# A change to a kernel

A Trainium2 kernel in raw Bass. Each change is traced through the code before it is run; then its result is given, and at the end why.

## The inputs

From the reference program:

~~~python
D_MODEL = 1024
BATCH = 1
SEQ = 256
DEPTH = 1
CHUNK = 64
PLE_DIM = 256
RMS_EPS = 1e-6
LN_EPS = 1e-5
SGU_HEADS = 8
SGU_HEAD_DIM = 128
SGU_WIDTH = SGU_HEADS * SGU_HEAD_DIM
SGU_LEN = 128
SSM_HEADS = 16
SSM_HEAD_DIM = 64
SSM_INNER = SSM_HEADS * SSM_HEAD_DIM
SSM_GROUPS = 4
SSM_STATE = 128
SSM_CONV = 4
SSD_CHUNK = 128
SSM_CONV_DIM = SSM_INNER + 2 * SSM_GROUPS * SSM_STATE
N_EXPERTS = 32
TOP_K = 4
D_FF_EXPERT = 1024
SWIGLU_LIMIT = 7.0
SWIGLU_ALPHA = 1.702
MOE_BLOCK = 256
OFF_U = 0
OFF_V = OFF_U + SGU_WIDTH
OFF_Z = OFF_V + SGU_WIDTH
OFF_XBC = OFF_Z + SSM_INNER
OFF_DT = OFF_XBC + SSM_CONV_DIM
OFF_GA = OFF_DT + SSM_HEADS
OFF_GB = OFF_GA + D_MODEL
IN_PROJ_DIM = OFF_GB + D_MODEL
kernel_name = "hybrid_sgu_ssd_moe_streaming_block"
_drawn_inputs = setup_inputs
def setup_inputs(seed: int = 0) -> dict:
    key = jax.random.key(seed)
    ks = iter(jax.random.split(key, 40))
    def nrm(shape, scale):
        return jax.random.normal(next(ks), shape, jnp.float32) * scale
    def gain(shape):
        return 1.0 + nrm(shape, 0.05)
    L = DEPTH
    dt0 = jnp.exp(jax.random.uniform(next(ks), (L, SSM_HEADS), jnp.float32)
                  * (math.log(0.1) - math.log(0.001)) + math.log(0.001))
    dt_bias = dt0 + jnp.log(-jnp.expm1(-dt0))
    a_log = jnp.log(jax.random.uniform(next(ks), (L, SSM_HEADS), jnp.float32, 1.0, 16.0))
    return {
        "x": nrm((BATCH, SEQ, D_MODEL), 1.0),
        "p": nrm((L, BATCH, SEQ, PLE_DIM), 1.0),
        "mix_norm": gain((L, D_MODEL)),
        "w_in": nrm((L, D_MODEL, IN_PROJ_DIM), D_MODEL ** -0.5),
        "sgu_ln_g": gain((L, SGU_WIDTH)),
        "sgu_ln_b": nrm((L, SGU_WIDTH), 0.02),
        "sgu_w": nrm((L, SGU_HEADS, SGU_LEN, SGU_LEN), SGU_LEN ** -0.5),
        "sgu_b": 1.0 + nrm((L, SGU_HEADS, SGU_LEN), 0.1),
        "conv_w": nrm((L, SSM_CONV, SSM_CONV_DIM), SSM_CONV ** -0.5),
        "conv_b": nrm((L, SSM_CONV_DIM), 0.02),
        "dt_bias": dt_bias,
        "a_log": a_log,
        "d_skip": 1.0 + nrm((L, SSM_HEADS), 0.1),
        "ssm_norm": gain((L, SSM_INNER)),
        "w_branch_a": nrm((L, SGU_WIDTH, D_MODEL), SGU_WIDTH ** -0.5),
        "w_branch_b": nrm((L, SSM_INNER, D_MODEL), SSM_INNER ** -0.5),
        "w_out": nrm((L, D_MODEL, D_MODEL), D_MODEL ** -0.5),
        "ffn_norm": gain((L, D_MODEL)),
        "w_router": nrm((L, D_MODEL, N_EXPERTS), D_MODEL ** -0.5),
        "b_router": nrm((L, N_EXPERTS), 0.01),
        "w1": nrm((L, N_EXPERTS, D_MODEL, 2 * D_FF_EXPERT), D_MODEL ** -0.5),
        "b1": nrm((L, N_EXPERTS, 2 * D_FF_EXPERT), 0.01),
        "w2": nrm((L, N_EXPERTS, D_FF_EXPERT, D_MODEL), D_FF_EXPERT ** -0.5),
        "b2": nrm((L, N_EXPERTS, D_MODEL), 0.01),
        "ple_norm": gain((L, D_MODEL)),
        "w_ple_gate": nrm((L, D_MODEL, D_MODEL), D_MODEL ** -0.5),
        "w_ple_proj": nrm((L, PLE_DIM, D_MODEL), PLE_DIM ** -0.5),
        "final_norm": gain((D_MODEL,)),
    }
def setup_inputs(seed=0):
    import zlib
    import numpy as np
    out = dict(_drawn_inputs(seed))
    spreads = {}
    factors = {'sgu_ln_b': 3.396, 'b1': 8.0, 'b2': 8.0, 'ple_norm': 7.762}
    for name, (base, spread) in spreads.items():
        noise = np.random.default_rng([zlib.crc32(name.encode()), seed]).standard_normal(out[name].shape)
        drawn = base * np.exp(spread * noise) if base else spread * noise
        out[name] = __import__('jax').numpy.asarray(drawn.astype(out[name].dtype))
    for name, factor in factors.items():
        out[name] = (out[name] * factor).astype(out[name].dtype)
    return out
~~~

## The kernel

This version passes the check below. Parts that the changes do not touch are left out, as marked.

~~~python
from contextlib import ExitStack
import concourse.bass as bass
from concourse import mybir
FP32 = mybir.dt.float32
FP32R = mybir.dt.float32r
I32 = mybir.dt.int32
ALU = mybir.AluOpType
ACT = mybir.ActivationFunctionType
AX = mybir.AxisListType
P = 128
D = 1024
TOKENS = 256
TT = TOKENS // P
KT = D // P
W = 512
HALVES = D // W
CHUNK = 64
SGU_HEADS = 8
HEADS = 16
# ... lines 20 to 23 left out
CONV_TILES = 16
TAPS = 4
B0, C0 = 8, 12
PLE = 256
E = 32
TOPK = 4
F = 1024
LIMIT = 7.0
ALPHA = 1.702
RMS_EPS = 1e-6
LN_EPS = 1e-5
BIG = 3.0e38
OFF_U, OFF_V, OFF_Z, OFF_XBC = 0, D, 2 * D, 3 * D
OFF_DT = OFF_XBC + CONV_TILES * P
OFF_GA = OFF_DT + HEADS
OFF_GB = OFF_GA + D
SLOTS = 64
OVF = TOKENS * TOPK // SLOTS
RW1, RW2 = 2, 4
W1C, W2C = KT // RW1, KT // RW2
NCH = W1C + W2C
# ... lines 45 to 51 stand in the diff
WEIGHTS += [(n, b, kh) for n in NATURAL for b in range(2) for kh in range(2)]
HALF_OF = {name: i for i, name in enumerate(WEIGHTS)}
NB = 4
FIRST_WA = HALF_OF["wa", 0, 0]
SPLIT = HALF_OF["pg", 0, 0]
def unit_order():
    two = [(a, b) for a in range(TT) for b in range(2)]
    nat = lambda n: [(n, b, t) for b in range(HALVES) for t in range(TT)]
# ... lines 60 to 83 left out
BANKS = 8
ROWS = {"ple": 0, "sgu_b": 8, "conv_b": 16, "conv_w": 32, "ffn": 32 + TAPS * CONV_TILES}
NROWS = ROWS["ffn"] + KT
XBC_HALVES = 8
def build(nc, x_in, p_in, mix_norm, w_in, sgu_ln_g, sgu_ln_b, sgu_w, sgu_b, conv_w, conv_b, dt_bias,
# ... lines 89 to 91 left out
    with ctx:
        def sb(name, shape, dt=FP32):
            return ctx.enter_context(nc.sbuf_tensor(name, shape, dt))
        def sem(name):
            return ctx.enter_context(nc.semaphore(name))
        def alias(name, at, shape, dt=FP32R):
            with ExitStack() as inner:
                if at:
                    inner.enter_context(nc.sbuf_tensor(f"below_{name}", [P, at // 4], FP32))
                return inner.enter_context(nc.sbuf_tensor(name, shape, dt))
        X_AT, HT_AT = 0, TT * D * 4
        BLK_AT = HT_AT + KT * TOKENS * 4
        RING_AT = BLK_AT + NB * HALF * 4
        CHUNK_BYTES = 2 * F * 4
        XBC_AT = RING_AT + RING * CHUNK_BYTES
        GB_AT = XBC_AT + CONV_TILES * TOKENS * 4 + 4 * TT * D * 4
        esel = alias("esel", XBC_AT + 3712 * 4, [P, P])
        b1_pair = alias("b1_pair", GB_AT + D * 4, [P, D])
        a_hi = alias("a_hi", X_AT, [P, KT, TOKENS])
        a_lo = alias("a_lo", HT_AT, [P, KT, TOKENS])
        b_hi = alias("b_hi", RING_AT + 6 * CHUNK_BYTES, [P, KT, TOKENS])
        b_lo = alias("b_lo", RING_AT + 7 * CHUNK_BYTES, [P, KT, TOKENS])
# ... lines 114 to 119 stand in the diff
        hT = sb("hT", [P, KT, TOKENS])
        blk = sb("blk", [P, NB, HALF])
        wring = sb("wring", [P, RING, 2 * F])
        xbcT = sb("xbcT", [P, CONV_TILES, TOKENS])
        vz = sb("vz", [P, 2, TT * D])
        u = sb("u", [P, TT, D])
        ga = sb("ga", [P, TT, D])
        gb = sb("gb", [P, TT, D])
        ident = sb("ident", [P, P])
        upper = sb("upper", [P, P])
        strict = sb("strict", [P, P])
        ones = sb("ones", [P, P])
# ... lines 132 to 135 left out
        paramT = sb("paramT", [P, NROWS])
        wr = sb("wr", [P, KT, E])
        br = sb("br", [P, E])
        dtb = sb("dtb", [P, HEADS])
        alog = sb("alog", [P, HEADS])
        dskip = sb("dskip", [P, HEADS])
        ssq = sb("ssq", [P, TT])
        rstd = sb("rstd", [P, TT])
# ... lines 144 to 149 stand in the diff
        dtx = sb("dtx", [P, 6, TT, HEADS])
        dt = sb("dt", [P, TT, HEADS])
        adt = sb("adt", [P, TT, HEADS])
        acs = sb("acs", [P, TT, 2, HEADS])
        edec = sb("edec", [P, TT, 2, HEADS])
        n_extra = sb("n_extra", [1, 1], I32)
        ids = sb("ids", [1, OVF], I32)
# ... lines 157 to 173 left out
        ln_g, ln_b = chunk(10, 0, D), chunk(10, D, D)
        sgu_nat = chunk(11, 0, D).rearrange("p (g s) -> p g s", g=SGU_HEADS)
        sgu_wT = chunk(11, D, D).rearrange("p (g s) -> p g s", g=SGU_HEADS)
        def flat(t):
            return t[:, :, :].rearrange("p a b -> p (a b)")
# ... lines 179 to 185 stand in the diff
        p_nat = xc[:, 2560:3072].rearrange("p (t n) -> p t n", t=TT)
        ssm_gain = xc[:, 3072:4096].rearrange("p (g n) -> p g n", g=GROUPS)
        mix_row = z[0:1, 0, :]
        fnorm = slots[7][:, 0:D]
# ... lines 190 to 192 left out
        xn = ga
# ... lines 194 to 196 left out
        y_sb = xc[:, 2560:3072]
        sel = xc[:, 3072:3200].rearrange("p (t s) -> p t s", t=TT)
        selg = xc[:, 3200:3456].rearrange("p (t s) -> p t s", t=TT)
        selgT = xc[:, 3456:3712].rearrange("p (t s) -> p t s", t=TT)
# ... lines 201 to 203 left out
        def table(at, n, rows=P):
# ... lines 205 to 224 left out
        banks = [ctx.enter_context(nc.psum_tensor(f"bank{i}", [P, W], FP32)) for i in range(BANKS)]
        ACC = [[banks[t * 2 + dh] for dh in range(2)] for t in range(TT)]
# ... lines 227 to 248 left out
        fnorm_loaded = sem("fnorm_loaded")
        pg_loaded = [sem(f"pg_loaded{i}") for i in range(4)]
        ovf_loaded = [sem(f"ovf_loaded{i}") for i in range(NCH)]
        b1_high = sem("b1_high")
        b1_low = sem("b1_low")
        wpp_loaded = sem("wpp_loaded")
# ... lines 255 to 267 stand in the diff
        sig_done = sem("sig_done")
        dt_neg = sem("dt_neg")
        dt_exp = sem("dt_exp")
        dt_one = sem("dt_one")
# ... lines 272 to 297 left out
        loaded = [sem(f"loaded{i}") for i in range(NSLOT)]
        chunk_used = sem("chunk_used")
# ... lines 300 to 310 left out
        selT_filled = sem("selT_filled")
        selT_done = sem("selT_done")
        loop_step = sem("loop_step")
        ovf_mm = sem("ovf_mm")
# ... lines 315 to 327 stand in the diff
        def wait_filled(eng, name):
            i = UNIT[name]
            eng.wait_ge(filled[i % BANKS], i // BANKS + 1)
        def wait_empty(eng, name):
# ... lines 332 to 344 left out
        def weights_used(eng, i):
            kind, b, part = WEIGHTS[i]
            if kind == "xbc":
                wait_filled(eng, (kind, b, part))
# ... lines 349 to 360 left out
        def seg4(ap):
            return ap.rearrange("p (a b) -> p a b", b=P)
# ... lines 363 to 366 left out
        def _(sp):
            def load_half(i):
                kind, b, part = WEIGHTS[i]
                if kind == "xbc":
                    at = OFF_XBC + (2 * b + part) * TOKENS
                    src = w_in[0, :, at:at + TOKENS]
                else:
                    src, off = {"v": (w_in, OFF_V), "u": (w_in, OFF_U), "z": (w_in, OFF_Z), "ga": (w_in, OFF_GA),
                                "gb": (w_in, OFF_GB), "wa": (w_branch_a, 0), "wb": (w_branch_b, 0), "wo": (w_out, 0),
                                "pg": (w_ple_gate, 0)}[kind]
                    src = src[0, part * W:(part + 1) * W, off + b * W:off + (b + 1) * W]
                src = src.rearrange("(k p) n -> p k n", p=P)
                dst = blk[:, i % NB, :].rearrange("p (k n) -> p k n", k=src.shape[1])
                sp.dma_start(dst, src).then_inc(blk_loaded[i % NB], 16)
            def load(dst, src, done):
                sp.dma_start(dst, src).then_inc(done, 16)
# ... lines 383 to 412 left out
            def load_chunk(g):
                sp.dma_start(slots[g % NSLOT], chunk_src(g // NCH, g % NCH)).then_inc(loaded[g % NSLOT], 16)
            for i in range(NB, SPLIT):
                weights_used(sp, i - NB)
                load_half(i)
                if i == HALF_OF["gb", 0, 0]:
                    wait_filled(sp, ("yo", 1))
# ... lines 420 to 423 left out
                if i == FIRST_WA + NB + 1:
                    sp.wait_ge(y_done, TT)
                    load_chunk(2)
                if i == HALF_OF["wb", 0, 0]:
                    sp.wait_ge(yssq_done, TT)
                    load(wpp, w_ple_proj[0].rearrange("(k p) n -> p k n", p=P), wpp_loaded)
                if i == HALF_OF["wb", 1, 0]:
                    wait_filled(sp, ("ybT", 1, 1))
# ... lines 432 to 434 left out
            sp.wait_ge(merged, 4)
# ... lines 436 to 438 left out
            wait_filled(sp, ("wo", 0, 1))
            load_chunk(4)
            load_chunk(5)
            sp.wait_ge(b1_low, 2)
            load(b2_all, b2[0], b2_loaded)
            wait_filled(sp, ("wo", 1, 1))
            for g in range(6, NSLOT):
                load_chunk(g)
            for g in range(NSLOT, 2 * NCH):
                sp.wait_ge(chunk_used, g - NSLOT + 1)
                load_chunk(g)
            with sp.Fori(0, (E - 2) // GROUP) as i:
                for r in range(GROUP):
                    for c in range(NCH):
                        g = NCH * (2 + r) + c
# ... lines 454 to 459 stand in the diff
                sp.wait_ge(ovf_dve, 5)
# ... lines 461 to 477 stand in the diff
        def _(pool):
            nc.gpsimd.memset(ident[:], 0.0)
            nc.gpsimd.memset(upper[:], 1.0)
            nc.gpsimd.memset(strict[:], 1.0)
            nc.gpsimd.memset(ones[:], 1.0)
            nc.gpsimd.iota(slot_id[:].rearrange("p (a s) -> p a s", a=2), pattern=[[0, 2], [1, SLOTS]], base=0,
# ... lines 484 to 493 left out
            def subtract(dst, raw, hi, done):
                nc.gpsimd.tensor_tensor(dst, raw, hi.bitcast(FP32), ALU.subtract).then_inc(done, 1)
# ... lines 496 to 505 left out
            for i, r in enumerate((1, 3)):
                if i:
                    pool.wait_ge(b1_low, i)
                part = slice(r * E, (r + 1) * E)
                subtract(b1_pair[part, :], b1_raw[part, :], b1_pair[part, :], b1_low)
        @block.tensor
        def _(pe):
            mm = nc.tensor.matmul
            def transposes(name, parts):
                wait_empty(pe, name)
                bank = bank_of(name)
# ... lines 517 to 526 left out
            def three(out, lhs, rhs, start, stop):
                mm(out, lhs[1], rhs[0], start=start, stop=False)
                mm(out, lhs[0], rhs[0], start=False, stop=False)
                return mm(out, lhs[0], rhs[1], start=False, stop=stop)
            def natural(kind, hi, lo, blocks=range(HALVES), between=None):
                for b in blocks:
                    for t in range(TT):
                        wait_empty(pe, (kind, b, t))
                    for kh in range(2):
                        i = HALF_OF[kind, b, kh]
                        pe.wait_ge(nat_low, i - XBC_HALVES + 1)
                        for t in range(TT):
                            for kk in range(4):
                                k = 4 * kh + kk
                                cols = slice(t * P, (t + 1) * P)
# ... lines 542 to 560 left out
            for b in range(4):
                for j in range(2):
# ... lines 563 to 565 left out
                    for c in range(2):
                        col = lambda ap, k: ap[:, k * TOKENS + c * P:k * TOKENS + (c + 1) * P]
                        to = bank_of(name)[:, c * TOKENS:(c + 1) * TOKENS]
# ... lines 569 to 585 left out
            for t in range(TT):
                for k in range(KT):
                    cols, heads = slice(t * P, (t + 1) * P), slice(k * HEADS, (k + 1) * HEADS)
# ... lines 589 to 730 left out
            mm(rank[:, 2 * E:3 * E], ones[:], mask[:, 1, :], start=False, stop=True,
               skip_group_check=True).then_inc(full(name), 1)
# ... lines 733 to 739 left out
            def scatter(wait):
                wait()
                for t in range(TT):
                    for dh in range(2):
                        last = mm(ACC[t][dh][:, :], selgT[dh * SLOTS:(dh + 1) * SLOTS, t, :],
                                  y_sb[dh * SLOTS:(dh + 1) * SLOTS, :], start=False, stop=True, skip_group_check=True)
                return last
# ... lines 747 to 755 left out
            def expert(j, at, arrived, first=False, last_one=False):
# ... lines 757 to 770 left out
                for g, bank in enumerate((GLU, LIN)):
                    last = mm(bank[:, :], esel[:, :], b1_pair[:, g * W:(g + 1) * W], start=False, stop=True,
                              skip_group_check=True)
# ... lines 774 to 821 left out
            def first_ready():
                pe.wait_ge(sel_done, 1)
                pe.wait_ge(xp_done, 2 * HALVES)
# ... lines 825 to 833 left out
            with pe.If(n > 0):
# ... lines 835 to 839 left out
                mm(TB[0:E, 1:2], upper[0:E, 0:E], ecnt[:, 1:2], start=True, stop=True).then_inc(ovf_mm, 1)
# ... lines 841 to 849 left out
                for r in range(4):
                    mm(TB[r * E:(r + 1) * E, 480:480 + OVF], ident[0:E, 0:E], onehot[0:E, E:E + OVF], start=True, stop=True)
                mm(TB[0:1, 448:448 + OVF], row_id[:], onehot[0:E, E:E + OVF], start=True, stop=True).then_inc(ovf_mm, 1)
                pe.wait_ge(ovf_dve, 5)
                pe.wait_ge(y_copied, E)
                gather(lambda: pe.wait_ge(sel_done, E + 1))
                with pe.Fori(0, n) as q:
# ... lines 857 to 881 stand in the diff
            def split(i, parts=range(2)):
                act.wait_ge(blk_loaded[i % NB], 16 * (i // NB + 1))
                if i < XBC_HALVES:
                    for c in parts:
# ... lines 886 to 904 stand in the diff
                for c in range(2):
                    ct = 4 * b + 2 * j + c
                    wcol = ROWS["conv_w"] + (TAPS - 1) * CONV_TILES + ct
                    last = fn(xbcT[:, ct, :], bank_of(name)[:, c * TOKENS:(c + 1) * TOKENS], ACT.Identity,
                              bias=paramT[:, ROWS["conv_b"] + ct:ROWS["conv_b"] + ct + 1], scale=paramT[:, wcol:wcol + 1])
                last.then_inc(tap_done, 1)
            def conv_sigmoid(b, j):
                act.wait_ge(conv_done, 2 * b + j + 1)
                ct = 4 * b + 2 * j
                fn(bank_of(("xbc", b, j))[:, :], xbcT[:, ct:ct + 2, :].rearrange("p c t -> p (c t)"),
                   ACT.Sigmoid).then_inc(sig_done, 1)
            def high_parts(kind, dst):
                for t in range(TT):
                    for h in range(2):
                        name = (kind, t, h)
                        wait_filled(act, name)
                        fn(dst[:, 4 * h:4 * h + 4, t * P:(t + 1) * P], seg4(bank_of(name)[:, :]),
                           ACT.Copy).then_inc(act_high, 1)
            split(0, [0])
            act.wait_ge(xn_done, 2 * TT)
# ... lines 925 to 930 left out
            fn(wdt_hi[:], wdt.rearrange("p k h -> p (k h)"), ACT.Copy).then_inc(wdt_high, 1)
# ... lines 932 to 941 left out
            fn(dtx[:, 2], dtx[:, 1], ACT.Exp).then_inc(dt_exp, 1)
            fn(alog[:], alog[:], ACT.Exp)
            act.wait_ge(dt_one, 1)
            fn(dtx[:, 4], dtx[:, 3], ACT.Ln).then_inc(dt_ln, 1)
# ... lines 946 to 976 left out
            for b in range(HALVES):
# ... lines 978 to 981 left out
                for t in range(TT):
                    wait_filled(act, ("z", b, t))
                    fn(z[:, t, b * W:(b + 1) * W], bank_of(("z", b, t))[:, :], ACT.Sigmoid).then_inc(zsig_done, 1)
# ... lines 985 to 987 left out
            for t in range(TT):
                act.wait_ge(y_done, t + 1)
                for g in range(GROUPS):
                    last = fn(xbcT[:, t * GROUPS + g, :], z[:, t, g * GDIM:(g + 1) * GDIM], ACT.Square,
                              accum_out=yssq[:, t, g:g + 1])
                last.then_inc(yssq_done, 1)
            act.wait_ge(yms_done, 1)
            fn(yssq[:], yssq[:], ACT.Sqrt).then_inc(yrstd_done, 1)
            for b in range(HALVES):
                if b:
                    split_ahead("ga", b)
                for t in range(TT):
                    name = ("ga", b, t)
                    wait_filled(act, name)
                    fn(ga[:, t, b * W:(b + 1) * W], bank_of(name)[:, :], ACT.Sigmoid).then_inc(empty(name), 1)
# ... lines 1003 to 1018 left out
            fn(b1_pair[:, :], b1_raw, ACT.Copy).then_inc(b1_high, 1)
            fn(table_out[:, 0:1], ones[:, 0:1], ACT.Sqrt)
            wait_taken(act, *all_of("mT"))
            for b in range(HALVES):
                for t in range(TT):
                    wait_taken(act, ("wo", b, t))
                    half = x[:, t, b * W:(b + 1) * W]
# ... lines 1026 to 1035 stand in the diff
                last = fn(ex[:, t, :], lg[:, t, 0:E], ACT.Exp, bias=ngm[:, t:t + 1])
# ... lines 1037 to 1060 stand in the diff
            cp = nc.vector.tensor_copy
            steps = [0]
            def link(ins):
# ... lines 1064 to 1082 stand in the diff
            def low_parts(kind, hi, lo, n):
                for t in range(TT):
                    for h in range(2):
                        n += 1
                        dve.wait_ge(act_high, n)
                        cols = (slice(None), slice(4 * h, 4 * h + 4), slice(t * P, (t + 1) * P))
                        name = (kind, t, h)
                        tt(lo[cols], seg4(bank_of(name)[:, :]), hi[cols].bitcast(FP32),
                           ALU.subtract).then_inc(empty(name), 1)
            def weight_low(*halves):
# ... lines 1093 to 1099 stand in the diff
                    cols = slice(h * W, (h + 1) * W)
                    stt(v[:, t, cols], x[:, t, cols], rstd[:, t:t + 1], banks[6 + h][:, :], ALU.mult,
                        ALU.mult).then_inc(xn_done, 1)
            low_parts("xT", a_hi, a_lo, 0)
            wait_filled(dve, ("param",))
            cp(paramT[:], bank_of(("param",))[:, 0:NROWS]).then_inc(empty(("param",)), 1)
# ... lines 1106 to 1118 left out
            def conv_silu(b, j, n):
# ... lines 1120 to 1123 left out
                tt(both, both, bank_of(name)[:, :], ALU.mult).then_inc(empty(name), 1)
# ... lines 1125 to 1212 left out
            for c in range(TT):
                for h in range(2):
                    name = ("mix", c, h)
                    wait_filled(dve, name)
                    for i in range(4):
                        g = 4 * h + i
                        r = ROWS["sgu_b"] + g
                        cols = u[:, c, g * P:(g + 1) * P]
# ... lines 1221 to 1243 left out
            for i, name in enumerate(all_of("z")):
# ... lines 1245 to 1248 left out
                cols = z[:, t, b * W:(b + 1) * W]
                tt(cols, cols, bank_of(name)[:, :], ALU.mult).then_inc(empty(name), 1)
            wait_taken(dve, *all_of("z"))
            def y_take(c, hf):
                name = ("yd", c, hf)
                cols = xs[:, c, hf * W:(hf + 1) * W]
# ... lines 1255 to 1283 left out
            def gate_a(b):
                for t in range(TT):
                    name = ("wa", b, t)
                    cols = ga[:, t, b * W:(b + 1) * W]
                    wait_filled(dve, name)
                    tt(cols, cols, bank_of(name)[:, :], ALU.mult).then_inc(empty(name), 1)
# ... lines 1290 to 1295 left out
            for name in all_of("wb"):
# ... lines 1297 to 1299 left out
                cols = slice(b * W, (b + 1) * W)
                wait_filled(dve, name)
                tt(gb[:, t, cols], gb[:, t, cols], bank_of(name)[:, :], ALU.mult).then_inc(empty(name), 1)
                wait_taken(dve, name)
                tt(ga[:, t, cols], ga[:, t, cols], gb[:, t, cols], ALU.add).then_inc(merged, 1)
# ... lines 1305 to 1307 left out
            def residual(b, t):
                name = ("wo", b, t)
                cols = x[:, t, b * W:(b + 1) * W]
                wait_filled(dve, name)
                tt(cols, cols, bank_of(name)[:, :], ALU.add).then_inc(empty(name), 1)
            def residual_T(t, h):
                name = ("fT", t, h)
                wait_filled(dve, name)
                cp(hT[:, 4 * h:4 * h + 4, t * P:(t + 1) * P], seg4(bank_of(name)[:, :])).then_inc(empty(name), 1)
            for h in range(2):
                for t in range(TT):
# ... lines 1319 to 1331 stand in the diff
            nc.vector.memset(lg[:, :, E:E + 4], BIG)
            nc.vector.memset(rep[:, :, TOPK:8], BIG)
            wait_taken(dve, name)
            for t in range(TT):
                last = nc.vector.max(top[:, t, :], lg[:, t, 0:E])
            link(last)
            ts(ngm, top[:, :, 0], -1.0, None, ALU.mult).then_inc(neg_max, 1)
            link(cp(rep[:, :, 0:TOPK], top[:, :, 0:TOPK]))
# ... lines 1340 to 1342 left out
            tt(mask, lg2[:, :, 0:E], lg[:, :, 0:E], ALU.not_equal).then_inc(mask_done, 1)
# ... lines 1344 to 1348 left out
            tt(gj[:, :, 0:E], ex, gsum.unsqueeze(2).to_broadcast([P, TT, E]), ALU.mult).then_inc(gate_done, 1)
# ... lines 1350 to 1360 left out
            def take_gathered():
                tt(xgT, YB[:, :].rearrange("p (k s) -> p k s", k=KT),
                   fgain[:, :].unsqueeze(2).to_broadcast([P, KT, SLOTS]), ALU.mult).then_inc(xg_done, 1)
            select(0)
            dve.wait_ge(gateT_filled, 1)
            cp(gateT, TB[0:E, 0:TOKENS]).then_inc(gateT_done, 1)
# ... lines 1367 to 1378 left out
            def expert(j, last_one=False):
                if not last_one:
                    select(j + 1)
                ts(esel[:, :], halves[:], onehot[:, bass.ds(j, 1)], None, ALU.mult)
                for t in range(TT):
                    last = ts(selg[:, t, :], slot_id[:], rj[:, t, bass.ds(j, 1)], gj[:, t, bass.ds(j, 1)],
                              ALU.is_equal, ALU.mult)
                last.then_inc(aux_done, 1)
                dve.wait_ge(hid_filled, j + 1)
                ts(g_sb, GLU[:, :], LIMIT, None, ALU.min).then_inc(g_done, 1)
                ts(lin_sb, LIN[:, :], LIMIT, -LIMIT, ALU.min, ALU.max).then_inc(loop_step, 1)
                dve.wait_ge(loop_step, 2 * j + 1)
                stt(act_sb, lin_sb, 1.0, g_sb, ALU.add, ALU.mult).then_inc(loop_step, 1)
                dve.wait_ge(loop_step, 2 * j + 2)
                dve.wait_ge(msig_done, j + 1)
                tt(act_p.rearrange("s (k p) -> s p k", k=RW2), act_sb.rearrange("s (p k) -> s p k", k=RW2),
                   sig_sb.rearrange("s (p k) -> s p k", k=RW2), ALU.mult).then_inc(actv_done, 1)
                if not last_one:
                    dve.wait_ge(gathered, j + 2)
                    take_gathered()
                dve.wait_ge(actT_filled, j + 1)
                cp(actT, TB[:, :]).then_inc(actT_done, 1)
                dve.wait_ge(selT_filled, j + 1)
                cp(selgT.rearrange("p t s -> p (t s)"), (GLU if last_one else TB)[:, 0:TT * P]).then_inc(selT_done, 1)
# ... lines 1403 to 1408 stand in the diff
                olink(cp(ecnt[:, 0:1], TB[0:E, 0:1]))
                olink(ts(ecnt[:, 1:2], ecnt[:, 0:1], float(SLOTS), None, ALU.is_gt))
                olink(stt(ecnt[:, 1:2], ecnt[:, 0:1], 2.0 * SLOTS, ecnt[:, 1:2], ALU.is_gt, ALU.add))
                stt(ecnt[:, 1:2], ecnt[:, 0:1], 3.0 * SLOTS, ecnt[:, 1:2], ALU.is_gt, ALU.add).then_inc(ovf_dve, 1)
# ... lines 1413 to 1415 left out
                olink(tt(estart, ecnt[:, 2:3], ecnt[:, 1:2], ALU.subtract))
                olink(ts(ecnt[:, 3:4], estart, float(SLOTS), None, ALU.mult))
                olink(ts(ohtmp, slot_id[0:E, 0:OVF], estart, None, ALU.is_ge))
                stt(onehot[0:E, E:E + OVF], slot_id[0:E, 0:OVF], ecnt[:, 2:3], ohtmp, ALU.is_lt, ALU.mult).then_inc(ovf_dve, 1)
                ts(rankT, TB[0:E, P:P + TOKENS], ecnt[:, 3:4], None, ALU.add).then_inc(ovf_dve, 1)
# ... lines 1421 to 1427 left out
                cp(ids[:], TB[0:1, 448:448 + OVF]).then_inc(ovf_dve, 1)
                dve.wait_ge(ovf_dve, 5)
                select(E)
                dve.wait_ge(gathered, E + 1)
# ... lines 1432 to 1461 stand in the diff
_OUTS = [((1, TOKENS, D), "float32")]
def kernel(**inputs):
    import numpy as _np
# ... lines 1465 to 1479 left out
~~~

## The check

Each version is built for the chip and then run in the instruction-level simulator with its race detector on. The run must end, and the outputs must be finite and agree with the reference within bounds. A version can fail by a data race, a semaphore race, a deadlock, NaN or inf, wrong values, a read of memory that it has not written, or a refusal by the build. The simulator fills memory that was never written with NaN and refuses most reads of bytes that still belong to an earlier tile.

## Change 1, to the kernel above

~~~diff
--- before.py
+++ after.py
@@ -45,7 +45,7 @@
 RING = 2 * NCH
 NSLOT = 9
 GROUP = 3
-OVF_SLOTS = (0, 1, 2, 5, 6, 8)
+OVF_SLOTS = (0, 1, 2, 8, 0, 1)
 HALF = KT * TOKENS
 NATURAL = ("v", "u", "z", "ga", "gb", "wa", "wb", "wo", "pg")
 WEIGHTS = [("xbc", b, j) for b in range(4) for j in range(2)]
@@ -114,6 +114,9 @@
         blk_hi1 = alias("blk_hi1", RING_AT, [P, NB, HALF])
         blk_hi2 = alias("blk_hi2", RING_AT + 8 * CHUNK_BYTES, [P, NB, HALF])
         blk_lo = alias("blk_lo", BLK_AT, [P, NB, HALF])
+        pg_hi = [alias("pg_hi0", BLK_AT, [P, KT * W]), alias("pg_hi1", RING_AT + 10 * CHUNK_BYTES, [P, KT * W])]
+        pg_lo = [alias("pg_lo0", XBC_AT + CONV_TILES * TOKENS * 4, [P, KT * W]),
+                 alias("pg_lo1", RING_AT + 8 * CHUNK_BYTES, [P, KT * W])]
         wdt_hi = alias("wdt_hi", RING_AT + 4 * CHUNK_BYTES + 1792 * 4, [P, KT * HEADS])
         wdt_lo = alias("wdt_lo", RING_AT + 4 * CHUNK_BYTES + 1920 * 4, [P, KT * HEADS])
         x = sb("x", [P, TT, D])
@@ -144,6 +147,13 @@
         rstd1 = sb("rstd1", [P, TT])
         table_out = sb("table_out", [P, 8])
         ssq1 = sb("ssq1", [P, TT, HALVES])
+        part1 = sb("part1", [P, TT])
+        ssq2 = sb("ssq2", [P, TT, HALVES])
+        rstd2 = sb("rstd2", [P, TT])
+        ssq3 = sb("ssq3", [P, TT, 3])
+        part3 = sb("part3", [P, TT])
+        rstd3 = sb("rstd3", [P, TT])
+        eps = sb("eps", [P, 1])
         vstat = sb("vstat", [P, TT, 2, 6])
         vmean = sb("vmean", [P, TT, 2])
         yssq = sb("yssq", [P, TT, GROUPS])
@@ -179,7 +189,8 @@
         yproj = u
         xc = flat(xbcT)
         wpp = xc[:, 0:TT * D].rearrange("p (k n) -> p k n", k=PLE // P)
-        junk = xc[:, 0:TT * D].rearrange("p (t n) -> p t n", t=TT)
+        sg = xc[:, 0:TT * D].rearrange("p (t n) -> p t n", t=TT)
+        sq_junk = xc[:, 2 * D:2 * D + W]
         x1_junk = xc[:, 3072:3072 + W]
         pg = [slots[3], slots[4]]
         pT = xc[:, 2048:2560].rearrange("p (k t) -> p k t", k=PLE // P)
@@ -255,13 +266,13 @@
         p_loaded = sem("p_loaded")
         consts = sem("consts")
         ssq_done = sem("ssq_done")
-        ms_done = sem("ms_done")
-        rstd_done = sem("rstd_done")
+        eps_set = sem("eps_set")
+        root_done = sem("root_done")
         xn_done = sem("xn_done")
         wr_scaled = sem("wr_scaled")
         x1_sq = sem("x1_sq")
-        x1_ms = sem("x1_ms")
-        x1_rstd = sem("x1_rstd")
+        x1_part = sem("x1_part")
+        x1_root = sem("x1_root")
         xp_done = sem("xp_done")
         tap_done = sem("tap_done")
         conv_done = sem("conv_done")
@@ -315,13 +326,26 @@
         ovf_step = sem("ovf_step")
         ovf_dve = sem("ovf_dve")
         acc_done = sem("acc_done")
+        pg_high = sem("pg_high")
+        pg_low = sem("pg_low")
         x2_done = sem("x2_done")
-        x3_done = sem("x3_done")
         tail_filled = sem("tail_filled")
-        tail_hT = sem("tail_hT")
+        tail_high = sem("tail_high")
+        tail_low = sem("tail_low")
+        x2_sq = sem("x2_sq")
+        x2_sum = sem("x2_sum")
+        x2_root = sem("x2_root")
+        x2_rstd = sem("x2_rstd")
         tail_gate = sem("tail_gate")
         tail_sig = sem("tail_sig")
+        x3_done = sem("x3_done")
+        x3_sq = sem("x3_sq")
+        x3_part = sem("x3_part")
+        x3_root = sem("x3_root")
+        x3_rstd = sem("x3_rstd")
+        spread_done = sem("spread_done")
         out_ready = sem("out_ready")
+        half_ready = sem("half_ready")
         stored = sem("stored")
         def bank_of(name):
             return banks[UNIT[name] % BANKS]
@@ -454,6 +478,13 @@
                         slot = g % NSLOT
                         sp.wait_ge(chunk_used, NCH * GROUP * i + (g - NSLOT + 1))
                         sp.dma_start(slots[slot], chunk_src(GROUP * i + (2 + r), c)).then_inc(loaded[slot], 16)
+            for b in range(HALVES):
+                sp.wait_ge(chunk_used, NCH * E - NSLOT + b + 1)
+                for kh in range(2):
+                    src = w_ple_gate[0, kh * W:(kh + 1) * W, b * W:(b + 1) * W].rearrange("(k p) n -> p k n", p=P)
+                    load(pg[b][:, kh * HALF:(kh + 1) * HALF].rearrange("p (k n) -> p k n", n=W), src, pg_loaded[2 * b + kh])
+            sp.wait_ge(chunk_used, NCH * E - NSLOT + 5)
+            load(fnorm, final_norm.partition_broadcast(P), fnorm_loaded)
             sp.wait_ge(extra_done, 1)
             n = sp.value_load(n_extra[0:1, 0:1], min_val=0, max_val=OVF - 1)
             with sp.If(n > 0):
@@ -461,17 +492,12 @@
                 with sp.Fori(0, n) as q:
                     e = sp.value_load(ids[0:1, bass.ds(q, 1)], min_val=0, max_val=E - 1)
                     for c in range(NCH):
-                        sp.wait_ge(chunk_used, NCH * q + NCH * E)
+                        sp.wait_ge(chunk_used, NCH * q + (NCH * E + max(0, c - 3)))
                         sp.dma_start(slots[OVF_SLOTS[c]], chunk_src(e, c)).then_inc(ovf_loaded[c], 16)
-            for b in range(HALVES):
-                sp.wait_ge(chunk_used, NCH * E - NSLOT + b + 1)
-                for kh in range(2):
-                    src = w_ple_gate[0, kh * W:(kh + 1) * W, b * W:(b + 1) * W].rearrange("(k p) n -> p k n", p=P)
-                    load(pg[b][:, kh * HALF:(kh + 1) * HALF].rearrange("p (k n) -> p k n", n=W), src, pg_loaded[2 * b + kh])
-            sp.wait_ge(chunk_used, NCH * E - NSLOT + 5)
-            load(fnorm, final_norm.partition_broadcast(P), fnorm_loaded)
             for t in range(TT):
                 sp.wait_ge(out_ready, t + 1)
+                if t:
+                    sp.wait_ge(half_ready, 1)
                 sp.dma_start(out[0, t * P:(t + 1) * P, :], xn[:, t, :]).then_inc(stored, 16)
             sp.wait_ge(stored, 16 * TT)
         @block.gpsimd
@@ -857,25 +883,38 @@
                     expert(q + E, lambda c: slots[OVF_SLOTS[c]], lambda c: pe.wait_ge(ovf_loaded[c], 16 * q + 16))
             pe.wait_ge(y_copied, n + E)
             pe.wait_ge(selT_done, n + E)
-            scatter(lambda: None).then_inc(acc_done, 1)
-            for t in range(TT):
-                pe.wait_ge(xn_done, 2 * TT + t + 1)
-                for h in range(2):
+            for t in range(TT):
+                for dh in range(2):
+                    last = mm(ACC[t][dh][:, :], selgT[dh * SLOTS:(dh + 1) * SLOTS, t, :],
+                              y_sb[dh * SLOTS:(dh + 1) * SLOTS, :], start=False, stop=True, skip_group_check=True)
+                last.then_inc(acc_done, 1)
+            for h in range(2):
+                for t in range(TT):
+                    pe.wait_ge(x2_done, TT * h + t + 1)
                     for i in range(4):
-                        last = nc.tensor.transpose(banks[4 + 2 * t + h][:, i * P:(i + 1) * P],
-                                                   xn[:, t, (4 * h + i) * P:(4 * h + i + 1) * P], ident[:])
+                        last = nc.tensor.transpose(banks[4 + TT * h + t][:, i * P:(i + 1) * P],
+                                                   x[:, t, (4 * h + i) * P:(4 * h + i + 1) * P], ident[:])
                     last.then_inc(tail_filled, 1)
-            pe.wait_ge(tail_hT, 4)
-            for b in range(HALVES):
-                for kh in range(2):
-                    pe.wait_ge(pg_loaded[2 * b + kh], 16)
-                    for t in range(TT):
-                        for kk in range(4):
-                            k = 4 * kh + kk
-                            last = mm(banks[2 * b + t][:, :], hT[:, k, t * P:(t + 1) * P],
-                                      pg[b][:, k * W:(k + 1) * W], start=(k == 0), stop=(k == KT - 1))
-                        if kh == 1:
-                            last.then_inc(tail_gate, 1)
+            def gate(b, t, kh, to, at=0, n=W):
+                pe.wait_ge(pg_low, 2 * b + kh + 1)
+                pe.wait_ge(tail_low, TT * kh + t + 1)
+                for k in range(4 * kh, 4 * kh + 4):
+                    cols, tokens = slice(k * W + at, k * W + at + n), slice(t * P, (t + 1) * P)
+                    last = three(to[:, 0:n], (b_hi[:, k, tokens], b_lo[:, k, tokens]),
+                                 (pg_hi[b][:, cols], pg_lo[b][:, cols]), k == 0, k == KT - 1)
+                return last
+            for kh in range(2):
+                for t in range(TT):
+                    pe.wait_ge(x2_done, 3 if t else 1)
+                    last = gate(0, t, kh, banks[t])
+                    if kh:
+                        last.then_inc(tail_gate, 1)
+            pe.wait_ge(x2_done, 2 * TT)
+            gate(1, 0, 0, banks[2])
+            gate(1, 0, 1, banks[2]).then_inc(tail_gate, 1)
+            for at, to in ((0, banks[3]), (W // 2, banks[4])):
+                gate(1, 1, 0, to, at, W // 2)
+                gate(1, 1, 1, to, at, W // 2).then_inc(tail_gate, 1)
         @block.scalar
         def _(act):
             fn = nc.scalar.activation
@@ -886,19 +925,14 @@
                         fn(column_half(high(i), c), column_half(blk[:, i % NB, :], c), ACT.Copy).then_inc(blk_high, 1)
                 else:
                     fn(high(i), blk[:, i % NB, :], ACT.Copy).then_inc(blk_high, 1)
-            def square_sums(wait, n, junk):
-                for t in range(TT):
-                    wait(t)
-                    fn(junk[:, t, :], x[:, t, :], ACT.Square, accum_out=ssq[:, t:t + 1]).then_inc(ssq_done, 1)
-                act.wait_ge(ms_done, n + 1)
-                fn(rstd[:], ssq[:], ACT.Sqrt).then_inc(rstd_done, 1)
             act.wait_ge(consts, 1)
-            fn(vmean[:, 0, 0:1], ones[:, 0:1], ACT.Sqrt)
+            fn(table_out[:, 3:4], ones[:, 0:1], ACT.Sqrt)
             for t in range(TT):
                 act.wait_ge(x_loaded[t], 16)
                 fn(u[:, t, :], x[:, t, :], ACT.Square, accum_out=ssq[:, t:t + 1]).then_inc(ssq_done, 1)
-            act.wait_ge(ms_done, 1)
-            fn(rstd[:], ssq[:], ACT.Sqrt).then_inc(rstd_done, 1)
+            act.wait_ge(ssq_done, TT)
+            act.wait_ge(eps_set, 1)
+            fn(rstd[:], ssq[:], ACT.Sqrt, bias=eps[:], scale=1.0 / D).then_inc(root_done, 1)
             def taps(b, j):
                 name = ("xbc", b, j)
                 wait_filled(act, name)
@@ -1026,10 +1060,14 @@
                     if b + t:
                         act.wait_ge(x1_sq, TT * b + t)
                     fn(x1_junk, half, ACT.Square, accum_out=ssq1[:, t, b:b + 1]).then_inc(x1_sq, 1)
+                    if b + t == HALVES:
+                        act.wait_ge(x1_sq, TT * HALVES)
+                        act.wait_ge(x1_part, 1)
+                        for r in range(TT):
+                            last = fn(rstd1[:, r:r + 1], ssq1[:, r, 1:2], ACT.Sqrt, bias=part1[:, r:r + 1], scale=1.0 / D)
+                        last.then_inc(x1_root, 1)
                     fn(xp[:, t, b * W:(b + 1) * W].rearrange("p (c k q) -> p c q k", k=RW1, q=P),
                        half.rearrange("p (c q k) -> p c q k", k=RW1, q=P), ACT.Copy).then_inc(xp_done, 1)
-            act.wait_ge(x1_ms, 1)
-            fn(rstd1[:], ssq[:], ACT.Sqrt).then_inc(x1_rstd, 1)
             fn(table_out[:, 1:2], ones[:, 0:1], ACT.Exp)
             act.wait_ge(neg_max, 1)
             for t in range(TT):
@@ -1037,24 +1075,80 @@
             last.then_inc(lexp_done, 1)
             embed(1, 1)
             fn(table_out[:, 2:3], ones[:, 0:1], ACT.Sigmoid)
-            def expert(j):
+            def gated(j):
                 act.wait_ge(g_done, j + 1)
                 fn(sig_sb, g_sb, ACT.Sigmoid, scale=ALPHA).then_inc(msig_done, 1)
+            def take_y(j):
                 act.wait_ge(chunk_used, NCH * j + NCH)
                 fn(y_sb, YB[:, :], ACT.Copy).then_inc(y_copied, 1)
-            with act.Fori(0, E) as j:
-                expert(j)
+            def gate_high(b, kh):
+                act.wait_ge(pg_loaded[2 * b + kh], 16)
+                act.wait_ge(chunk_used, NCH * E - NSLOT + 3 + b)
+                for k in range(4 * kh, 4 * kh + 4):
+                    gain = paramT[:, ROWS["ple"] + k:ROWS["ple"] + k + 1]
+                    fn(pg_hi[b][:, k * W:(k + 1) * W], pg[b][:, k * W:(k + 1) * W], ACT.Copy, scale=gain).then_inc(pg_high, 1)
+            with act.Fori(0, E - 1) as j:
+                gated(j)
+                take_y(j)
+            gated(E - 1)
+            gate_high(0, 0)
+            take_y(E - 1)
             act.wait_ge(extra_done, 1)
             n = act.value_load(n_extra[0:1, 0:1], min_val=0, max_val=OVF - 1)
             with act.If(n > 0):
                 with act.Fori(0, n) as q:
-                    expert(q + E)
-            square_sums(lambda t: act.wait_ge(x2_done, t + 1), 1, junk)
-            for b in range(HALVES):
-                for t in range(TT):
-                    act.wait_ge(tail_gate, 2 * b + t + 1)
-                    fn(junk[:, t, b * W:(b + 1) * W], banks[2 * b + t][:, :], ACT.Sigmoid).then_inc(tail_sig, 1)
-            square_sums(lambda t: act.wait_ge(x3_done, t + 1), 2, junk)
+                    gated(q + E)
+                    take_y(q + E)
+            gate_high(0, 1)
+            for h in range(2):
+                for t in range(TT):
+                    act.wait_ge(tail_filled, TT * h + t + 1)
+                    fn(b_hi[:, 4 * h:4 * h + 4, t * P:(t + 1) * P], seg4(banks[4 + TT * h + t][:, :]),
+                       ACT.Copy).then_inc(tail_high, 1)
+            gate_high(1, 0)
+            gate_high(1, 1)
+            for h in range(2):
+                for t in range(TT):
+                    i = TT * h + t
+                    if i:
+                        act.wait_ge(x2_sq, i)
+                    fn(sq_junk, x[:, t, h * W:(h + 1) * W], ACT.Square, accum_out=ssq2[:, t, h:h + 1]).then_inc(x2_sq, 1)
+            fn(table_out[:, 4:5], ones[:, 0:1], ACT.Sqrt)
+            act.wait_ge(x2_sum, 1)
+            fn(rstd2[:], ssq[:], ACT.Sqrt, bias=eps[:], scale=1.0 / D).then_inc(x2_root, 1)
+            fn(table_out[:, 5:6], ones[:, 0:1], ACT.Sigmoid)
+            act.wait_ge(x2_rstd, 1)
+            def sigmoid(t, at, n, i, bank):
+                act.wait_ge(tail_gate, i)
+                fn(sg[:, t, at:at + n], bank[:, 0:n], ACT.Sigmoid,
+                   scale=rstd2[:, t:t + 1]).then_inc(tail_sig, 1)
+            def square(t, at, n, part, i):
+                act.wait_ge(x3_done, i)
+                act.wait_ge(x3_sq, i - 1) if i > 1 else act.wait_ge(x2_sq, 4)
+                fn(sq_junk[:, 0:n], x[:, t, at:at + n], ACT.Square, accum_out=ssq3[:, t, part:part + 1]).then_inc(x3_sq, 1)
+            def root(t, part):
+                act.wait_ge(x3_part, t + 1)
+                act.wait_ge(x3_sq, 3 if t == 0 else 5)
+                fn(rstd3[:, t:t + 1], ssq3[:, t, part:part + 1], ACT.Sqrt, bias=part3[:, t:t + 1],
+                   scale=1.0 / D).then_inc(x3_root, 1)
+            sigmoid(0, 0, W, 1, banks[0])
+            sigmoid(1, 0, W, 2, banks[1])
+            square(0, 0, W, 0, 1)
+            square(1, 0, W, 0, 2)
+            sigmoid(0, W, W, 3, banks[2])
+            fn(table_out[:, 6:7], ones[:, 0:1], ACT.Sqrt)
+            square(0, W, W, 1, 3)
+            root(0, 1)
+            fn(table_out[:, 7:8], ones[:, 0:1], ACT.Sigmoid)
+            sigmoid(1, W, W // 2, 4, banks[3])
+            sigmoid(1, W + W // 2, W // 2, 5, banks[4])
+            fn(table_out[:, 0:1], ones[:, 0:1], ACT.Sqrt)
+            square(1, W, W // 2, 1, 4)
+            square(1, W + W // 2, W // 2, 2, 5)
+            root(1, 2)
+            act.wait_ge(x3_rstd, TT)
+            act.wait_ge(spread_done, 1)
+            fn(xn[:, 1, 0:W], sg[:, 1, 0:W], ACT.Copy, scale=rstd3[:, 1:2]).then_inc(half_ready, 1)
         @block.vector
         def _(dve):
             ts, tt, stt = nc.vector.tensor_scalar, nc.vector.tensor_tensor, nc.vector.scalar_tensor_tensor
@@ -1064,19 +1158,12 @@
                 steps[0] += 1
                 ins.then_inc(dve_step, 1)
                 dve.wait_ge(dve_step, steps[0])
-            def norm(n, dst, wait=None):
-                dve.wait_ge(ssq_done, TT * (n + 1))
-                link(ts(ssq[:], ssq[:], 1.0 / D, RMS_EPS, ALU.mult, ALU.add))
-                nc.vector.reciprocal(ssq[:], ssq[:]).then_inc(ms_done, 1)
-                dve.wait_ge(rstd_done, n + 1)
-                if dst is not None:
-                    for t in range(TT):
-                        ts(dst[:, t, :], x[:, t, :], rstd[:, t:t + 1], None, ALU.mult).then_inc(xn_done, 1)
             osteps = [0]
             def olink(ins):
                 osteps[0] += 1
                 ins.then_inc(ovf_step, 1)
                 dve.wait_ge(ovf_step, osteps[0])
+            nc.vector.memset(eps[:], RMS_EPS).then_inc(eps_set, 1)
             for a in range(2):
                 for b in range(2):
                     nc.vector.memset(halves[a * SLOTS:(a + 1) * SLOTS, b * SLOTS:(b + 1) * SLOTS], float(a == b))
@@ -1093,7 +1180,8 @@
                 for i in halves:
                     dve.wait_ge(blk_high, rounded(i))
                     tt(blk_lo[:, i % NB, :], blk[:, i % NB, :], high(i).bitcast(FP32), ALU.subtract).then_inc(nat_low, 1)
-            norm(0, None)
+            dve.wait_ge(root_done, 1)
+            link(nc.vector.reciprocal(rstd[:], rstd[:]))
             dve.wait_ge(gain_spread, 1)
             for t in range(TT):
                 for h in range(HALVES):
@@ -1319,13 +1407,13 @@
                     residual(h, t)
                 for t in range(TT):
                     residual_T(t, h)
-            dve.wait_ge(x1_sq, 2 * HALVES)
-            link(tt(ssq[:], ssq1[:, :, 0], ssq1[:, :, 1], ALU.add))
-            link(ts(ssq[:], ssq[:], 1.0 / D, RMS_EPS, ALU.mult, ALU.add))
-            nc.vector.reciprocal(ssq[:], ssq[:]).then_inc(x1_ms, 1)
+                if h == 0:
+                    dve.wait_ge(x1_sq, TT)
+                    ts(part1[:], ssq1[:, :, 0], 1.0 / D, RMS_EPS, ALU.mult, ALU.add).then_inc(x1_part, 1)
+            dve.wait_ge(x1_root, 1)
+            link(nc.vector.reciprocal(rstd1[:], rstd1[:]))
             name = ("logit",)
             wait_filled(dve, name)
-            dve.wait_ge(x1_rstd, 1)
             for t in range(TT):
                 last = stt(lg[:, t, 0:E], bank_of(name)[:, t * E:(t + 1) * E], rstd1[:, t:t + 1], br[:], ALU.mult, ALU.add)
             last.then_inc(empty(name), 1)
@@ -1403,6 +1491,14 @@
             with dve.Fori(0, E - 1) as j:
                 expert(j)
             expert(E - 1, last_one=True)
+            def gate_low(b, kh):
+                for k in range(4 * kh, 4 * kh + 4):
+                    gain = paramT[:, ROWS["ple"] + k:ROWS["ple"] + k + 1]
+                    dve.wait_ge(pg_high, KT * b + k + 1)
+                    last = stt(pg_lo[b][:, k * W:(k + 1) * W], pg[b][:, k * W:(k + 1) * W], gain,
+                               pg_hi[b][:, k * W:(k + 1) * W].bitcast(FP32), ALU.mult, ALU.subtract)
+                last.then_inc(pg_low, 1)
+            gate_low(0, 0)
             n = dve.value_load(n_extra[0:1, 0:1], min_val=0, max_val=OVF - 1)
             with dve.If(n > 0):
                 dve.wait_ge(ovf_mm, 1)
@@ -1432,30 +1528,54 @@
                 take_gathered()
                 with dve.Fori(0, n) as q:
                     expert(q + E)
-            dve.wait_ge(acc_done, 1)
-            for t in range(TT):
-                for dh in range(2):
-                    cols = x[:, t, dh * W:(dh + 1) * W]
-                    last = tt(cols, cols, ACC[t][dh][:, :], ALU.add)
-                last.then_inc(x2_done, 1)
-            norm(1, xn)
-            for t in range(TT):
-                for h in range(2):
-                    gain = paramT[:, ROWS["ple"] + 4 * h:ROWS["ple"] + 4 * h + 4].unsqueeze(2).to_broadcast([P, 4, P])
-                    dve.wait_ge(tail_filled, 2 * t + h + 1)
-                    tt(hT[:, 4 * h:4 * h + 4, t * P:(t + 1) * P], seg4(banks[4 + 2 * t + h][:, :]), gain, ALU.mult).then_inc(tail_hT, 1)
-            for b in range(HALVES):
-                for t in range(TT):
-                    cols = slice(b * W, (b + 1) * W)
-                    dve.wait_ge(tail_sig, 2 * b + t + 1)
-                    link(tt(junk[:, t, cols], junk[:, t, cols], yproj[:, t, cols], ALU.mult))
-                    last = tt(x[:, t, cols], x[:, t, cols], junk[:, t, cols], ALU.add)
-                    if b == HALVES - 1:
-                        last.then_inc(x3_done, 1)
-            norm(2, None)
+            for h in range(2):
+                for t in range(TT):
+                    cols = x[:, t, h * W:(h + 1) * W]
+                    dve.wait_ge(acc_done, TT if h else t + 1)
+                    tt(cols, cols, ACC[t][h][:, :], ALU.add).then_inc(x2_done, 1)
+            for h in range(2):
+                for t in range(TT):
+                    cols = (slice(None), slice(4 * h, 4 * h + 4), slice(t * P, (t + 1) * P))
+                    dve.wait_ge(tail_high, TT * h + t + 1)
+                    tt(b_lo[cols], seg4(banks[4 + TT * h + t][:, :]), b_hi[cols].bitcast(FP32),
+                       ALU.subtract).then_inc(tail_low, 1)
+            gate_low(0, 1)
+            gate_low(1, 0)
+            gate_low(1, 1)
+            dve.wait_ge(x2_sq, 2 * TT)
+            tt(ssq[:], ssq2[:, :, 0], ssq2[:, :, 1], ALU.add).then_inc(x2_sum, 1)
+            dve.wait_ge(x2_root, 1)
+            nc.vector.reciprocal(rstd2[:], rstd2[:]).then_inc(x2_rstd, 1)
+            def embedded(t, at, n, i):
+                cols = (slice(None), t, slice(at, at + n))
+                dve.wait_ge(tail_sig, i)
+                link(tt(sg[cols], sg[cols], yproj[cols], ALU.mult))
+                tt(x[cols], x[cols], sg[cols], ALU.add).then_inc(x3_done, 1)
+            def finish(t, cols):
+                stt(xn[:, t, cols], x[:, t, cols], rstd3[:, t:t + 1], fnorm[:, cols], ALU.mult, ALU.mult).then_inc(out_ready, 1)
+            embedded(0, 0, W, 1)
+            embedded(1, 0, W, 2)
             dve.wait_ge(fnorm_loaded, 16)
-            for t in range(TT):
-                stt(xn[:, t, :], x[:, t, :], rstd[:, t:t + 1], fnorm, ALU.mult, ALU.mult).then_inc(out_ready, 1)
+            dve.wait_ge(x3_done, 2)
+            tt(sg[:, 1, 0:W], x[:, 1, 0:W], fnorm[:, 0:W], ALU.mult).then_inc(spread_done, 1)
+            dve.wait_ge(x3_sq, 2)
+            ts(part3[:, 0:1], ssq3[:, 0, 0:1], 1.0 / D, RMS_EPS, ALU.mult, ALU.add).then_inc(x3_part, 1)
+            embedded(0, W, W, 3)
+            dve.wait_ge(x3_root, 1)
+            nc.vector.reciprocal(rstd3[:, 0:1], rstd3[:, 0:1]).then_inc(x3_rstd, 1)
+            dve.wait_ge(x3_rstd, 1)
+            dve.wait_ge(x3_done, 3)
+            finish(0, slice(0, D))
+            embedded(1, W, W // 2, 4)
+            embedded(1, W + W // 2, W // 2, 5)
+            dve.wait_ge(x3_sq, 4)
+            link(tt(part3[:, 1:2], ssq3[:, 1, 0:1], ssq3[:, 1, 1:2], ALU.add))
+            ts(part3[:, 1:2], part3[:, 1:2], 1.0 / D, RMS_EPS, ALU.mult, ALU.add).then_inc(x3_part, 1)
+            dve.wait_ge(x3_root, 2)
+            nc.vector.reciprocal(rstd3[:, 1:2], rstd3[:, 1:2]).then_inc(x3_rstd, 1)
+            dve.wait_ge(x3_rstd, 2)
+            dve.wait_ge(x3_done, 5)
+            finish(1, slice(W, D))
 _INS = ["x", "p", "mix_norm", "w_in", "sgu_ln_g", "sgu_ln_b", "sgu_w", "sgu_b", "conv_w", "conv_b", "dt_bias", "a_log",
         "d_skip", "ssm_norm", "w_branch_a", "w_branch_b", "w_out", "ffn_norm", "w_router", "b_router", "w1", "b1", "w2",
         "b2", "ple_norm", "w_ple_gate", "w_ple_proj", "final_norm"]
~~~

### Trace

1. Hunks in order.
- `OVF_SLOTS` becomes (0,1,2,8,0,1).
- New aliases: `pg_hi` at BLK_AT and ring chunk 10, `pg_lo` at the vz offset and ring chunk 8.
- New [P,small] tensors: `part1`, `ssq2`, `rstd2`, `ssq3`, `part3`, `rstd3`, `eps`.
- `junk` is replaced by `sg` (xc 0:2048) and `sq_junk` (xc 2048:2560). Semaphores are renamed and added.
- SP: the `pg` and `fnorm` loads move ahead of the overflow block, the overflow loads get a per-chunk wait, and the second store also waits `half_ready`.
- PE: scatter signals per token tile, raw `x` is transposed into banks 4 to 7, and the gate uses split `three` products in banks 0 to 4.
- ACT and DVE: sqrt first and reciprocal afterwards, weights split with the ple gain, and a tail in pieces.

2. Space. X_AT=0, hT at 8192, blk at 16384, ring at 49152, xbcT at 147456, vz at 163840, GB_AT=196608, and gb ends at 204800. Each new alias is KT*W*4=16384 bytes. `pg_hi0` covers the first half of blk; `pg_lo0` covers exactly vz. The true growth is 76 bytes of payload in seven tensors. Declarations in between are left out, so no total can be formed; the growth is small.

3. Which slots do the aliases hit? A slot is 4096 floats. The table is left out. The early loads that are printed agree with one reading: `pg_hi0` (blk halves 0 and 1, free after wo block 0) as slot 5, and `pg_lo` lying over `pg` itself (slots 3 and 4), as `blk_lo` lies over `blk`. The waits `NCH * E - NSLOT + 3 + b` fit: 192-9+3=186. The last chunk of slot 5 is 185 (185%9=5), released at 186; slot 6 is released at 187. The overflow set {0,1,2,8} avoids 3 to 7. Whether `b_hi`/`b_lo` (ring 6, 7) fall on slot 8 rather than on `fnorm` in slot 7 rests on the omitted table, so no fault is drawn from it.

4. In-place low parts. ACT copies `pg[b]` slice k times gain, then increments `pg_high`. DVE waits `KT * b + k + 1` and computes pg*gain-pg_hi over that slice. ACT no longer needs slice k at that point. The order of increments is (0,0),(0,1),(1,0),(1,1) on ACT, matching DVE's calls. That closes the overwrite question.

5. Overflow loads. With q=0: c=0..3 wait 192, c=4 waits 193, c=5 waits 194. Slot 0 is reused only after the expert's chunk 0 is counted, slot 1 after chunk 1. With q=1: c=0 waits 198, all six chunks. PE reads c=4 after the w1 chunks, so it does not need c=4 to release chunk 0. Each `ovf_loaded[c]` rises once per q. No cycle, no early overwrite.

6. The moved pg loads wait 184 and 185, fnorm waits 188=slot 7's release. The last ring load, 191, waited only 183. ACT at `gate_high(0, 0)` sits between `gated(31)` and `take_y(31)`; its DMA needs chunks 183 and 184, both of expert 30, so PE cannot be waiting for ACT there. DVE's `gate_low(0, 0)` follows the last expert and only needs pg_high 4. Closed.

7. First norm. ACT waits its own `ssq_done` 2 and `eps_set` 1, writes sqrt(ssq/D+eps); DVE waits `root_done` and links the reciprocal. `eps` is memset by DVE before that wait. The self-wait on ACT covers the accumulator read that the Trainium skill (VectorE: DVE Perf Modes) warns is stale otherwise.

8. Router norm. DVE at h=0 waits x1_sq 2; ACT's b=0 squares need only wo(0,t) taken, done just before. ACT at b=1, t=1 (b+t==2) waits x1_sq 4 and x1_part 1. The bias is ssq1[:,r,0]/D+eps, the input ssq1[:,r,1]. The sum is complete. DVE reads column 0 while ACT writes column 1: disjoint. `x1_root` then link gives the same 1/rms.

9. Scatter and PSUM. `acc_done` 1 covers banks 0, 1; 2 covers 2, 3. DVE reads bank 0 at 1, bank 2 at 2, then banks 1 and 3 after 2. Does DVE read a bank that PE writes? At acc_done 1, PE writes banks 2, 3 and DVE reads 0: different banks. The Trainium skill (PSUM — Partial Sum Buffer) makes the bank the unit that matters.

10. Transposes go to 4, 5, 6, 7 after x2_done 1..4. Their old readers are covered by `y_copied` n+E and `selT_done` n+E, since DVE's other reads precede its selT copy. ACT copies bank 4+i, DVE subtracts after `tail_high` i+1, so the two never read one bank together.

11. Gate. Bank 1 was ACC[0][1], read at x2_done 3; PE waits 3. Banks 2 and 3 wait 4. Bank 4 held transpose (0,0), read by DVE at tail_low 1; `gate(1, 1, ...)` waits tail_low 2 and 4. Groups open together are in banks 0 and 1, separate zero regions. The k==0 product starts, k==7 stops, 24 products each. `tail_gate` counts 1,2,3,4,5 map to banks 0,1,2,3,4, as `sigmoid` expects, with columns 512:768 and 768:1024 for the last two.

12. Arithmetic. The gain is in the weights, indexed by k and partition, matching "(k p) n". rstd2 is a per-token scale at the sigmoid, tokens being the output partitions. Algebra holds. ssq2 has four parts; DVE waits x2_sq 4, ACT takes `x2_sum`, DVE inverts, ACT waits `x2_rstd`.

13. Is x overwritten while read? DVE's add comes after x2_sq 4 and after PE's transposes, which tail_low follows. `sq_junk` lies over `pT`, whose matmuls precede the experts. Its repeated writes wait x2_sq or x3_sq each time.

14. Tail by hand. DVE: embedded 1, 2, then x3_done 2 before `sg[:, 1, 0:W]` is rewritten, so the add has read it. x3_sq 2, part3[0]; embedded 3; ACT square 3, root with x3_part 1 and x3_sq 3. Finish(0). Embedded 4, 5: ACT has issued both sigmoids before square 4. DVE waits x3_sq 4, whose part 1 exists; ACT root waits 5 and part 2. x3_rstd 2 releases ACT's half and DVE's half of xn[1], disjoint columns. SP waits both. No cycle.

15. Legality. `table_out` has 8 columns, highest index 7. The [P,1] scales and biases are SBUF fp32. A `Copy` with a pointer scale on an FP32R output is new in the printed part; ScalarE's page gives scale as an immediate or per-partition pointer. Halves of 256 columns fit a bank.

16. Forecast: no printed line gives a failure. The riskiest access is the in-place `pg_lo` write over slots still feeding ACT, closed by `dve.wait_ge(pg_high, KT * b + k + 1)`. The residual doubt is the omitted slot table, in particular `fnorm` against `b_hi`. A pass is expected.

Verdict before the run: it passes the check (chance of passing: 77 in 100).

### Result

The version passed the check. It also gave the right result on a Trainium2 chip.

## Why change 1 passed

A near version failed with a data race:

~~~text
PsumBankConflict: PSUM bank conflict (core 0): Activation READ(bank3) and the earlier PE WRITE(bank3) both use PSUM bank 3, partitions 0-31, and nothing orders them: the earlier instruction is PE instruction #4015 and engine Activation is only synchronized with PE instructions through #3993.
Prior Instruction I-2966 :  PE Matmult out=[dt.float32@bank3_set+256:[[512, 128], [1, 256]]] in=[dt.float32r@pg_hi1_set+3840:[[4096, 128], [1, 256]], dt.float32r@b_lo_set+1920:[[2048, 128], [1, 128]]] start_tensor_calc=False stop_tensor_calc=False tile_size=(128, 128) tile_position=(0, 0) 
[cut]
~~~

From that version to this one (the hunks that bear on the fault; 2 others are left out):

~~~diff
--- before.py
+++ after.py
@@ -896,10 +896,10 @@
                                                    x[:, t, (4 * h + i) * P:(4 * h + i + 1) * P], ident[:])
                     last.then_inc(tail_filled, 1)
-            def gate(b, t, kh, at=0, n=W):
+            def gate(b, t, kh, to, at=0, n=W):
                 pe.wait_ge(pg_low, 2 * b + kh + 1)
                 pe.wait_ge(tail_low, TT * kh + t + 1)
                 for k in range(4 * kh, 4 * kh + 4):
                     cols, tokens = slice(k * W + at, k * W + at + n), slice(t * P, (t + 1) * P)
-                    last = three(banks[2 * b + t][:, at:at + n], (b_hi[:, k, tokens], b_lo[:, k, tokens]),
+                    last = three(to[:, 0:n], (b_hi[:, k, tokens], b_lo[:, k, tokens]),
                                  (pg_hi[b][:, cols], pg_lo[b][:, cols]), k == 0, k == KT - 1)
                 return last
@@ -907,13 +907,13 @@
                 for t in range(TT):
                     pe.wait_ge(x2_done, 3 if t else 1)
-                    last = gate(0, t, kh)
+                    last = gate(0, t, kh, banks[t])
                     if kh:
                         last.then_inc(tail_gate, 1)
             pe.wait_ge(x2_done, 2 * TT)
-            gate(1, 0, 0)
-            gate(1, 0, 1).then_inc(tail_gate, 1)
-            for at in (0, W // 2):
-                gate(1, 1, 0, at, W // 2)
-                gate(1, 1, 1, at, W // 2).then_inc(tail_gate, 1)
+            gate(1, 0, 0, banks[2])
+            gate(1, 0, 1, banks[2]).then_inc(tail_gate, 1)
+            for at, to in ((0, banks[3]), (W // 2, banks[4])):
+                gate(1, 1, 0, to, at, W // 2)
+                gate(1, 1, 1, to, at, W // 2).then_inc(tail_gate, 1)
         @block.scalar
         def _(act):
@@ -1119,7 +1119,7 @@
             fn(table_out[:, 5:6], ones[:, 0:1], ACT.Sigmoid)
             act.wait_ge(x2_rstd, 1)
-            def sigmoid(t, at, n, i):
+            def sigmoid(t, at, n, i, bank):
                 act.wait_ge(tail_gate, i)
-                fn(sg[:, t, at:at + n], banks[2 * (at // W) + t][:, at % W:at % W + n], ACT.Sigmoid,
+                fn(sg[:, t, at:at + n], bank[:, 0:n], ACT.Sigmoid,
                    scale=rstd2[:, t:t + 1]).then_inc(tail_sig, 1)
             def square(t, at, n, part, i):
@@ -1132,15 +1132,15 @@
                 fn(rstd3[:, t:t + 1], ssq3[:, t, part:part + 1], ACT.Sqrt, bias=part3[:, t:t + 1],
                    scale=1.0 / D).then_inc(x3_root, 1)
-            sigmoid(0, 0, W, 1)
-            sigmoid(1, 0, W, 2)
+            sigmoid(0, 0, W, 1, banks[0])
+            sigmoid(1, 0, W, 2, banks[1])
             square(0, 0, W, 0, 1)
             square(1, 0, W, 0, 2)
-            sigmoid(0, W, W, 3)
+            sigmoid(0, W, W, 3, banks[2])
             fn(table_out[:, 6:7], ones[:, 0:1], ACT.Sqrt)
             square(0, W, W, 1, 3)
             root(0, 1)
             fn(table_out[:, 7:8], ones[:, 0:1], ACT.Sigmoid)
-            sigmoid(1, W, W // 2, 4)
-            sigmoid(1, W + W // 2, W // 2, 5)
+            sigmoid(1, W, W // 2, 4, banks[3])
+            sigmoid(1, W + W // 2, W // 2, 5, banks[4])
             fn(table_out[:, 0:1], ones[:, 0:1], ACT.Sqrt)
             square(1, W, W // 2, 1, 4)
~~~

The easiest place to break was the last gate block, `gate(1, 1, ...)`, computed in two column halves so that ACT can begin its sigmoid on the first half early. The near version put both halves in `banks[3]`, at `at:at + n`. After the first half `tail_gate` reached 4, and ACT then read bank 3 while PE wrote columns 256 to 511 of it.

The message shows this. PE #4015 writes `bank3_set+256` from `pg_hi1_set+3840`, and 7 * 512 + 256 = 3840 is k = 7. A half has 24 products; #3993 plus 22 is the first product of k = 7, so #3993 is the last product of the first half. The reader is likely `sigmoid(1, W, W // 2, 4)`; the cut message does not name it.

The deciding rule is the message's bank check, and the PSUM page agrees: two engines on one bank and quadrant collide even at disjoint columns. Here `for at, to in ((0, banks[3]), (W // 2, banks[4]))` sends the second half to bank 4, so ACT reads bank 3 while PE writes bank 4. Bank 4's transpose was already read: `gate` waits for `tail_low`, and DVE signals that after `tail_high`. The near version on a chip: not run.

The trace in hindsight. The forecast was right. Step 11 decided it: it matched `tail_gate` counts 4 and 5 to banks 3 and 4 and closed bank 4's earlier transpose with `tail_low`. It did not say why the halves need separate banks, namely that count 4 lets ACT read while PE is still writing the second half. Step 16 called the `pg_lo` overwrite riskiest and missed this place.

Step 6 is false in "its DMA needs chunks 183 and 184". The load for `gate_high(0, 0)` waits for count 184, so chunk 183 is the last it needs; ACT itself waits for 186, up to chunk 185, still expert 30.

Steps 3, 4 and 10 rested on left-out lines. The pass settles `fnorm` against `b_hi` for the simulated run; the slot table stays unprinted.

To carry over. When a PSUM result is split into column pieces so that another engine can read the first while PE writes the next, check that the pieces lie in different banks, since a semaphore per piece does not make disjoint columns of one bank safe.
